# A change to a kernel

A Trainium2 kernel in raw Bass. Each change is traced through the code before it is run; then its result is given, and at the end why.

## The inputs

From the reference program:

~~~python
D_MODEL = 1024
BATCH = 1
SEQ = 256
DEPTH = 2
PLE_DIM = 256
HEAD_DIM = 128
MIX_WIDTH = D_MODEL
N_HEADS_A = MIX_WIDTH // (2 * HEAD_DIM)
A_QK_DIM = HEAD_DIM // 2
A_V_DIM = HEAD_DIM
N_HEADS_B = MIX_WIDTH // (2 * HEAD_DIM)
N_HEADS_C = MIX_WIDTH // HEAD_DIM
ROPE_THETA = 500000.0
ROPE_FRACTION = 4
QBLK = 128
DILATED_PATTERNS = ((128, 1), (512, 4), (2048, 16))
FORGET_BIAS_INIT = 2.0
RMS_EPS = 1e-6
N_EVEN = (DEPTH + 1) // 2
N_ODD = DEPTH // 2
A_QK_WIDTH = N_HEADS_A * 2 * A_QK_DIM
A_V_WIDTH = N_HEADS_A * A_V_DIM
B_WIDTH = N_HEADS_B * HEAD_DIM
EVEN_IN = 2 * A_QK_WIDTH + A_V_WIDTH + 3 * B_WIDTH + N_HEADS_B + MIX_WIDTH
ODD_IN = 4 * MIX_WIDTH
GRID_W = 64
CTX_LEN = 256
HEAD_DIM_2 = 64
A_HEADS = (D_MODEL // HEAD_DIM_2) // 2
A_KV_HEADS = 2
A_WIDTH = A_HEADS * HEAD_DIM_2
B_HEADS = (D_MODEL // HEAD_DIM_2) // 2
B_WIDTH_2 = B_HEADS * HEAD_DIM_2
DECAY_LORA = 64
ICLR_LORA = 64
GATE_LORA = 128
C_HEADS = D_MODEL // HEAD_DIM_2
C_KV_HEADS = 4
def setup_inputs(seed=0):
    out = dict(first_inputs(seed))
    for name, value in second_inputs(seed + 1).items():
        if name != "x":
            out[name + "_2"] = value
    return out
def setup_inputs(seed=0):
    import zlib
    import numpy as np
    out = dict(_drawn_inputs(seed))
    spreads = {}
    factors = {'norm_g': 4.308,
     'b_forget': 64.0,
     'qn_a': 8.0,
     'kn_a': 8.0,
     'qn_b': 8.0,
     'kn_b': 8.0,
     'lam_q1': 8.0,
     'lam_q2': 2.767,
     'subln_g': 8.0,
     'qn_c': 8.0,
     'kn_c': 8.0,
     'b_mod_2': 11.476,
     'q_gain_2': 64.0,
     'k_gain_2': 64.0,
     'rwkv_w2_2': 5.659,
     'rwkv_a0_2': 3.381,
     'rwkv_a2_2': 2.744,
     'rwkv_k_k_2': 64.0,
     'rwkv_k_a_2': 59.576,
     'rwkv_gn_w_2': 64.0,
     'rwkv_gn_b_2': 64.0,
     'sink_2': 177.449,
     'ctx_2': 5.187,
     'c_ctx_2': 5.608,
     'ffn_in_2': 4.73,
     'ffn_out_2': 4.756,
     'rwkv_r_k_2': 8.0,
     'odd_w_in_2': 8.0,
     'odd_w_out_2': 8.0}
    for name, (base, spread) in spreads.items():
        noise = np.random.default_rng([zlib.crc32(name.encode()), seed]).standard_normal(out[name].shape)
        drawn = base * np.exp(spread * noise) if base else spread * noise
        out[name] = __import__('jax').numpy.asarray(drawn.astype(out[name].dtype))
    for name, factor in factors.items():
        out[name] = (out[name] * factor).astype(out[name].dtype)
    return out
~~~

## The kernel

This version passes the check below. Parts that the changes do not touch are left out, as marked.

~~~python
from contextlib import ExitStack
import numpy as np
import concourse.bass as bass
from concourse import mybir
ALU = mybir.AluOpType
ACT = mybir.ActivationFunctionType
F32 = mybir.dt.float32
F32R = mybir.dt.float32r
I32 = mybir.dt.int32
AX_X = mybir.AxisListType.X
P = 128
D = 1024
KC = D // P
SEQ = 256
CTX = 256
TOK = SEQ + CTX
COLS = 256
TILE = KC * COLS
RING = 3
BANKS = 8
# ... lines 21 to 23 left out
D_FF = 2816
FFC = D_FF // P
C = 64
EPS = 1e-6
# ... lines 28 to 32 left out
LEVELS = 6
# ... lines 34 to 36 left out
    def __init__(self, scores, parts, outs, dst, bufs, mask=None, mask_at=0, sink=None, pad=None, minus=False):
        self.scores, self.parts, self.outs, self.dst, self.bufs = scores, parts, outs, dst, bufs
        self.mask, self.mask_at, self.sink, self.pad, self.minus = mask, mask_at, sink, pad, minus
        self.width = sum(width for _, _, width, _ in scores)
# ... lines 41 to 93 left out
        later, earlier = (b, a) if direction == 0 else (a, b)
# ... lines 95 to 118 left out
    "window": 4 * SEQ, "pad_log": 2, "sel": 4 * SEQ, "wkv_masks": 2 * N_MASKS * C, "eye64": C, "reset": TOK,
}
# ... lines 121 to 127 stand in the diff
def columns(widths):
    at, out = 0, {}
# ... lines 130 to 134 left out
    for layer in range(2):
# ... lines 136 to 175 left out
        self.slot, self.taken = 0, 0
# ... lines 177 to 182 left out
FF_OUT_PARTS = [(0, 8), (8, 8), (16, 6)]
# ... lines 184 to 189 left out
    halves = [("v", tile, m, j) for j, tile in enumerate(mixer["v"]) for m in range(2)]
# ... lines 191 to 203 left out
        for what, later in (("rope", 12), ("stat", 10), ("root", 11), ("square", 9)):
# ... lines 205 to 225 left out
    for at, item in enumerate(main + [("none", 0)]):
        yield item
        for what, later in places:
# ... lines 229 to 238 left out
        self.flat, self.tok, self.gain, self.dim, self.scale, self.rope = flat, tok, gain, dim, scale, rope
# ... lines 240 to 251 left out
        for kind, tile, m, _ in mixer_halves(layer):
# ... lines 253 to 275 left out
        self.kind, self.tile, self.m, self.k0, self.nk, self.c = kind, tile, m, k0, nk, c
def ffn_halves(order, n):
    halves = []
    for at, (name, which, j) in enumerate(order):
# ... lines 280 to 287 left out
    halves = []
    for name, j in BLENDS[layer]:
        at = order.index((name, 0, j))
# ... lines 291 to 300 left out
    at = order.index(("w_out_2e", 0, 0))
# ... lines 302 to 305 left out
    def next(self):
        self.n += 1
        return (self.n - 1) % BANKS, (self.n - 1) // BANKS
# ... lines 309 to 312 left out
        before = self.seen.get(name, 0)
        self.seen[name] = before + more
        return before
def build(nc, ins, out):
    order = weight_order()
    with ExitStack() as ctx:
        def sb(name, shape, dt=F32, stack=ctx):
            return stack.enter_context(nc.sbuf_tensor(name, shape, dt))
        sems = {}
        def sem(name):
            if name not in sems:
                sems[name] = ctx.enter_context(nc.semaphore(name))
            return sems[name]
        psum = [ctx.enter_context(nc.psum_tensor(f"bank{b}", [P, 512], F32)) for b in range(BANKS)]
        bank_full = [sem(f"bank_full{b}") for b in range(BANKS)]
        bank_free = [sem(f"bank_free{b}") for b in range(BANKS)]
        slot_loaded = [sem(f"slot_loaded{r}") for r in range(RING)]
        x = sb("x", [P, KC, TOK])
        with ExitStack() as own:
            hn = sb("hn", [P, KC, TOK], F32, own)
        w_hi = sb("w_hi", [P, SPLITS, KC, P], F32R)
        w_lo = sb("w_lo", [P, SPLITS, KC, P], F32R)
        ring = [sb(f"ring{r}", [P, TILE]) for r in range(RING)]
# ... lines 336 to 341 left out
        c_silu = sb("c_silu", [P, 2, D])
        rstd = sb("rstd", [P, TOK])
# ... lines 344 to 346 left out
        ms2 = sb("ms2", [P, 2, TOK])
# ... lines 348 to 355 left out
        def param(name, k=0, n=1):
            a, _ = par_at[name]
            return par[:, a + k:a + k + n]
# ... lines 359 to 391 left out
        ph5 = phase("ffn", {n: ([P, k, TOK], F32R) for n, k in (("x_hi", KC), ("x_lo", KC), ("h_hi", FFC), ("h_lo", FFC))})
# ... lines 393 to 395 left out
        parts_of = [blend_halves(order, layer) for layer in range(2)]
        parts_out = out_halves(order)
        def split_half(n):
            if n < SPLITS:
                chunks = slice(FFC - 2 * (SPLITS - n), FFC - 2 * (SPLITS - n) + 2)
                return [ph5[name][:, chunks, :].rearrange("p c (k m) -> p (c k) m", m=P) for name in ("h_hi", "h_lo")]
            return w_hi[:, n % SPLITS], w_lo[:, n % SPLITS]
        def last_half(n):
            s = n % LAST_SPLITS
            return [ph5[name][:, 4 * s:4 * s + 4, SEQ:TOK].rearrange("p c (k m) -> p c k m", m=P) for name in ("h_hi", "h_lo")]
        def mixed_half(layer):
            return lambda n: (mixed[layer]["w_hi"][:, n % SPLITS], mixed[layer]["w_lo"][:, n % SPLITS])
# ... lines 408 to 652 left out
        def _(pool):
# ... lines 654 to 661 left out
        def _(pe):
            turns, tally = Turns(), Tally()
            tile_no = [0]
# ... lines 665 to 670 left out
            def take_bank():
                b, use = turns.next()
                if use:
                    pe.wait_ge(bank_free[b], use)
                return psum[b], bank_full[b]
            done_tiles, last_product = [0], [0]
            def take_tile():
                n = tile_no[0]
                tile_no[0] += 1
                if done_tiles[0]:
                    b, use = last_product[0] % BANKS, last_product[0] // BANKS
                    pe.wait_ge(bank_full[b], use + 1)
                    pe.nop().then_inc(sem("tile_used"), done_tiles[0])
                    done_tiles[0] = 0
                pe.wait_ge(slot_loaded[n % RING], 16 * (n // RING + 1))
                return ring[n % RING]
            def release_tile():
                done_tiles[0] += 1
                last_product[0] = turns.n - 1
            def first(mm):
                if done_tiles[0]:
                    mm.then_inc(sem("tile_used"), done_tiles[0])
                    done_tiles[0] = 0
            def start():
# ... lines 695 to 697 left out
            def sum_squares(c, tok):
                if c == 0:
                    sums.append(take_bank())
                    sums_base[0] = tally("squares", KC)
                bank, full = sums[-1]
                pe.wait_ge(sem("squares"), sums_base[0] + c + 1)
                mm = pe.matmul(bank[:, 0:tok], ones, squares[c % 4][:, 0:tok], start=c == 0, stop=c == KC - 1)
                if c < 4:
                    mm.then_inc(sem("square_taken"), 1)
                elif c == KC - 1:
                    mm.then_inc(full, 1)
            sums, sums_base = [], [0]
# ... lines 710 to 719 left out
            def wait_normed(kc):
                pe.wait_ge(sem("normed"), tally.seen.get("normed", 0) - KC + kc + 1)
# ... lines 722 to 724 left out
            def project(name, layer, tok):
                o = ph4["o"] if layer else ph2["o"]
                for c in range(KC):
                    m = c % 2
# ... lines 729 to 735 stand in the diff
                            first(mm)
# ... lines 737 to 747 stand in the diff
                    pe.wait_ge(sem("w_split"), b_w + c + 1)
                    tile_no[0] = h.tile + 1
                    if h.m == 1:
# ... lines 751 to 757 stand in the diff
                        mm = pe.matmul(bank[:, 0:tok], high[:, kc, :], hi, start=kc == 0, stop=False)
                        if kc == 0:
                            first(mm)
                        mm = pe.matmul(bank[:, 0:tok], high[:, kc, :], lo, start=False, stop=False)
                        if kc == 0 and c > 0:
# ... lines 763 to 773 stand in the diff
                steps = blend_steps(layer)
# ... lines 775 to 785 stand in the diff
                    high, low = mixed_half(layer)(n)
                    for kc in range(KC):
                        wait_normed(kc)
                        hi, lo = mixed[layer]["x_hi"][:, kc, :], mixed[layer]["x_lo"][:, kc, :]
# ... lines 790 to 792 left out
                        mm = pe.matmul(bank[:, :], high[:, kc, :], lo, start=False, stop=False)
                        if kc == 0 and n > 0:
                            mm.then_inc(sem("w_used"), 1)
# ... lines 796 to 828 stand in the diff
                        norms(what, i)
                    elif what == "unit":
                        if i < len(units):
                            pe.wait_ge(sem("heads_roped"), b_r + blend_needs(layer, i))
                        if i == 3:
                            b, use = held["v"]
                            pe.wait_ge(bank_free[b], use + 1)
# ... lines 836 to 856 left out
            def attention(us):
                n = len(us)
                b_p, b_t = tally("p_ready", n), tally("pT_ready", n)
                def step(i):
                    if i < n:
                        u = us[i]
                        bank, full = take_bank()
                        at = 0
# ... lines 865 to 941 left out
            def leave(layer):
# ... lines 943 to 972 left out
                for c in range(KC):
# ... lines 974 to 977 left out
                    for kc in range(KC):
                        if c == 0:
                            b, use = added[kc]
                            pe.wait_ge(bank_free[b], use + 1)
# ... lines 982 to 988 left out
                    if c >= 2:
                        sum_squares(c - 2, (SEQ, TOK)[layer])
                for c in (KC - 2, KC - 1):
                    sum_squares(c, (SEQ, TOK)[layer])
# ... lines 993 to 999 stand in the diff
                        release_tile()
                    if h.kind != "out" or h.k0 == 0:
                        if h.kind == "out" and h.m == 1:
                            second = take_bank()
                        else:
                            bank, full = take_bank()
                            if h.kind == "out":
# ... lines 1007 to 1025 stand in the diff
                        mm = pe.matmul(bank[:, 0:tok], w_high, lo, start=False, stop=False)
                        if kc == 0 and n > 0:
                            mm.then_inc(sem("w_used"), 1)
# ... lines 1029 to 1043 stand in the diff
                def rates(w, d, part):
                    rows, cols = by_head(d), (slice(0, TOK), half_cols[1], half_cols[0])[part]
                    for m in range(4):
# ... lines 1047 to 1059 left out
                def read(what, hf, g):
# ... lines 1061 to 1225 left out
        def _(act):
# ... lines 1227 to 1229 left out
            def link(ins):
                chain[0] += 1
                ins.then_inc(sem("act_step"), 1)
                act.wait_ge(sem("act_step"), chain[0])
            def full_bank():
                b, use = turns.next()
                act.wait_ge(bank_full[b], use + 1)
                return psum[b], bank_free[b]
            def wait_read(free):
                act.wait_ge(free, (turns.n - 1) // BANKS + 1)
            def start():
# ... lines 1241 to 1243 left out
                act.wait_ge(sem("params_in"), 16)
                bank, free = full_bank()
                nc.scalar.activation(lam[:, 2:4], bank[:, 0:2], ACT.Exp).then_inc(free, 1)
                other_table()
                act.wait_ge(sem("c_in"), 16)
                nc.scalar.activation(c_silu[:], c_silu[:], ACT.Silu).then_inc(sem("c_silu_ready"), 1)
# ... lines 1250 to 1256 stand in the diff
            def project_parts(tok):
                used = tally("w_used", KC - 1)
                act.dma_start(c_silu[:], ins["c"]).then_inc(sem("c_in"), 16)
                split_high(parts_out, 0, used, mixed_half(0), 0)
                for kc in range(KC):
                    nc.scalar.activation(ph2["x_hi"][:, kc, 0:tok], ph2["o"][:, kc, 0:tok], ACT.Copy).then_inc(sem("o_hi_ready"), 1)
                split_high(parts_out, 1, used, mixed_half(0), 0)
                came = []
                for c in range(KC):
# ... lines 1266 to 1272 stand in the diff
                        act.wait_ge(bank_free[b], use + 1)
                        square(c - 1, tok)
# ... lines 1275 to 1283 stand in the diff
                norms, (scores, _) = head_norms(blend_steps(layer)), attention(units)
                def dense(n):
# ... lines 1286 to 1292 left out
                    if layer:
                        nc.scalar.activation(ph4["q"][:, h.c, :], bank[:, :], ACT.Copy,
                                             scale=1.0 if h.c >= 8 else 0.125).then_inc(free, 1)
# ... lines 1296 to 1298 left out
                def values():
                    for half in range(2 if layer else 1):
                        bank, free = full_bank()
                        v = ph4["v"][:, 2 * half:2 * half + 2, :] if layer else ph2["v"][:, :, :]
                        nc.scalar.activation(v.rearrange("p t c -> p (t c)"), bank[:, :], ACT.Copy).then_inc(free, 1)
# ... lines 1304 to 1332 left out
            def exp_and_ln():
                if table[0] != "natural_log_exp_and_others":
                    table[0] = "natural_log_exp_and_others"
# ... lines 1336 to 1342 stand in the diff
                link(nc.scalar.activation(r, v, ACT.Ln))
                nc.scalar.activation(r, r, ACT.Exp, scale=-0.5).then_inc(sem("root_ready"), 1)
            def square(c, tok):
                if c >= 4:
                    act.wait_ge(sem("square_taken"), taken[0] + c - 3)
# ... lines 1348 to 1350 left out
            taken = [0]
            def split_high(halves, n, used, place=split_half, private=SPLITS):
                h = halves[n]
                act.wait_ge(slot_loaded[h.tile % RING], 16 * (h.tile // RING + 1))
                if n >= SPLITS + private:
                    act.wait_ge(sem("w_used"), used + n - SPLITS + 1)
                nc.scalar.activation(place(n)[0][:, 0:h.nk, :], raw_half(h), ACT.Copy).then_inc(sem("w_hi_ready"), 1)
            def split_high_last(halves, n, used):
                h = halves[n]
                act.wait_ge(slot_loaded[h.tile % RING], 16 * (h.tile // RING + 1))
                if n >= LAST_SPLITS:
                    act.wait_ge(sem("w_used"), used + n - LAST_SPLITS + 1)
                nc.scalar.activation(last_half(n)[0][:, 0:h.nk // 2], raw_last(h), ACT.Copy).then_inc(sem("w_hi_ready"), 1)
            def norm_stage(kind, which, tok, summed):
                exp_and_ln()
                if not summed:
# ... lines 1367 to 1373 stand in the diff
                            split_high_last(halves_of[3], n, 0)
                        else:
# ... lines 1376 to 1382 stand in the diff
                    for kc in range(KC):
                        act.wait_ge(sem("x_scaled"), b + kc + 1)
                        for k in range(tok // SEQ):
                            cols = slice(k * SEQ, (k + 1) * SEQ)
                            last = nc.scalar.activation(hn[:, kc, cols], hn[:, kc, cols], ACT.Identity,
                                                        scale=modv[:, layer, v + 1, kc, k:k + 1],
                                                        bias=modv[:, layer, v, kc, k:k + 1])
                        link(last)
                        x_hi = (ph5 if kind == "split" else mixed[layer])["x_hi"]
                        nc.scalar.activation(x_hi[:, kc, 0:tok], hn[:, kc, 0:tok], ACT.Copy).then_inc(sem("x_hi_ready"), 1)
# ... lines 1393 to 1408 left out
            def attention(us):
# ... lines 1410 to 1412 left out
                def step(i):
# ... lines 1414 to 1421 left out
                    if i < n:
# ... lines 1423 to 1425 left out
                        for k in range(u.parts):
                            last = nc.scalar.activation(u.bufs["p"][:, i % 3, k * w:(k + 1) * w], psum[b][:, k * w:(k + 1) * w], ACT.Exp,
# ... lines 1428 to 1500 left out
            def leave(layer):
# ... lines 1502 to 1508 left out
                def embedded(c):
                    act.wait_ge(sem("x_embedded"), b_x + c + 1)
                    if c >= 4:
                        act.wait_ge(sem("square_taken"), taken[0] + c - 3)
# ... lines 1513 to 1515 left out
                    nc.scalar.activation(squares[c % 4][:, 0:SEQ], hn[:, c, 0:SEQ], ACT.Square).then_inc(sem("squares"), 1)
                    if c == KC - 1:
# ... lines 1518 to 1528 stand in the diff
            def ffn(layer, which, tok):
                halves = halves_of[2 * layer + which]
# ... lines 1531 to 1533 left out
                def updated(h):
                    b, use = pair_of[h.c // 2][h.m]
                    act.wait_ge(bank_free[b], use + 1)
                    square(h.c, tok)
                pair_of = {}
                for n, h in enumerate(halves):
# ... lines 1540 to 1544 left out
                    if h.kind == "gate":
                        bank, free = full_bank()
                        nc.scalar.activation(ffn_gate[:, h.c % 2, 0:tok], bank[:, 0:tok], ACT.Silu).then_inc(sem("gate_ready"), 1)
                        act.wait_ge(sem("gate_ready"), b_g + h.c + 1)
                        act.nop().then_inc(free, 1)
                    elif h.kind == "up":
                        turns.next()
                        act.wait_ge(sem("product_ready"), b_p + h.c + 1)
                        nc.scalar.activation(ph5["h_hi"][:, h.c, 0:tok], ffn_hidden[:, h.c % 2, 0:tok],
                                             ACT.Copy).then_inc(sem("hidden_hi"), 1)
# ... lines 1555 to 1561 stand in the diff
                        updated(before)
                updated(h)
            def load_two():
                act.dma_start(ph2["const"][:], ins["two"]).then_inc(sem("two_in"), 16)
                act.dma_start(ph2["small"][:], ins["small_two"]).then_inc(sem("two_in"), 16)
            def load_window():
                act.dma_start(ph4["const"][:], ins["win"]).then_inc(sem("window_in"), 16)
            def recurrence():
                def rates(w, d, part):
                    other_table()
                    for m in range(4):
                        bank, free = full_bank()
                        if w == "w2" and d == 0:
                            last = nc.scalar.activation(ph3["lw"][:, m, :], bank[:, :], ACT.Sigmoid, bias=param("w0", m))
                        elif w == "w2":
                            for hf in (1, 0):
                                last = nc.scalar.activation(sig1[hf][:, m, :], bank[:, half_cols[hf]], ACT.Sigmoid, bias=param("w0", 4 + m))
                        else:
                            hf = 2 - part
                            last = nc.scalar.activation(rate[d][hf][:, m, :], bank[:, half_cols[hf]], ACT.Sigmoid, bias=param("a0", 4 * d + m))
# ... lines 1582 to 1601 left out
                def read(what, hf, g):
# ... lines 1603 to 1687 left out
        def _(dve):
# ... lines 1689 to 1691 left out
            def link(ins):
                chain[0] += 1
                ins.then_inc(sem("dve_step"), 1)
                dve.wait_ge(sem("dve_step"), chain[0])
            def full_bank():
                b, use = turns.next()
                dve.wait_ge(bank_full[b], use + 1)
                return psum[b], bank_free[b]
# ... lines 1700 to 1707 left out
                        dve.wait_ge(sem("c_silu_ready"), 2 if t else 1)
# ... lines 1709 to 1725 left out
            def start():
# ... lines 1727 to 1729 left out
                dve.wait_ge(bank_free[b], use + 1)
                link(V.tensor_tensor(lam[:, 4:5], lam[:, 3:4], lam[:, 2:3], ALU.subtract))
                link(V.tensor_scalar(lam[:, 5:6], lam[:, 4:5], -LAM_INIT, None, ALU.add))
                for k, (name, by) in enumerate((("qn_a", 64 ** -0.5), ("qn_b", 128 ** -0.5), ("qn_c", 128 ** -0.5),
                                                ("q_gain", 64 ** -0.5), ("subln", 1.0 - LAM_INIT))):
                    link(V.tensor_scalar(gains[:, k:k + 1], param(name), by, None, ALU.mult))
# ... lines 1736 to 1754 stand in the diff
            sums = []
            split_base = [0]
            def split_low(halves, n, place=split_half):
                h = halves[n]
                if n == 0:
                    split_base[0] = tally("w_hi_ready", len(halves))
                dve.wait_ge(sem("w_hi_ready"), split_base[0] + n + 1)
                high, low = place(n)
                V.tensor_tensor(low[:, 0:h.nk, :], raw_half(h), high[:, 0:h.nk, :].bitcast(F32),
                                ALU.subtract).then_inc(sem("w_split"), 1)
            def split_low_last(halves, n):
# ... lines 1766 to 1769 left out
                high, low = last_half(n)
                V.tensor_tensor(low[:, 0:h.nk // 2], raw_last(h), high[:, 0:h.nk // 2].bitcast(F32),
                                ALU.subtract).then_inc(sem("w_split"), 1)
            def norm(kind, which, tok, summed=None):
# ... lines 1774 to 1787 stand in the diff
                    to = ph5 if kind == "split" else mixed[which[0]]
                    V.tensor_tensor(to["x_lo"][:, kc, 0:tok], hn[:, kc, 0:tok], to["x_hi"][:, kc, 0:tok].bitcast(F32),
                                    ALU.subtract).then_inc(sem("normed"), 1)
# ... lines 1791 to 1806 stand in the diff
                b3 = bank[:, :].rearrange("p (s t) -> p s t", s=2)
                d3 = rec_chunks[c].rearrange("p (s t) -> p s t", s=2)
# ... lines 1809 to 1811 left out
                V.scalar_tensor_tensor(d3[:, :, 0:SEQ - 1], b3[:, :, 1:SEQ], param("mu", 15 + c),
                                       d3[:, :, 0:SEQ - 1], ALU.mult, ALU.add).then_inc(free, 1)
# ... lines 1814 to 1824 left out
                    V.tensor_tensor(ph2["x_lo"][:, kc, 0:tok], ph2["o"][:, kc, 0:tok], ph2["x_hi"][:, kc, 0:tok].bitcast(F32),
                                    ALU.subtract).then_inc(sem("o_split"), 1)
# ... lines 1827 to 1834 left out
            def blend(layer):
# ... lines 1836 to 1838 left out
                for what, i in blend_order(layer):
# ... lines 1840 to 1846 left out
                    elif what == "values":
                        for half in range(2 if layer else 1):
                            turns.next()
# ... lines 1850 to 1855 stand in the diff
                parts = [(0, slice(0, SEQ)), (1, slice(SEQ, TOK))][:tok // SEQ]
                for k, cols in parts:
                    last = V.scalar_tensor_tensor(x[:, c, cols], bank[:, cols], modv[:, layer, v, c, k:k + 1],
                                                  x[:, c, cols], ALU.mult, ALU.add)
                last.then_inc(free, 1)
# ... lines 1861 to 2028 left out
            def ffn(layer, which, tok):
# ... lines 2030 to 2035 left out
                for n, h in enumerate(halves):
# ... lines 2037 to 2050 left out
                    elif h.kind == "up":
# ... lines 2052 to 2056 left out
                        dve.nop().then_inc(free, 1)
                    else:
# ... lines 2059 to 2062 left out
                        if h.k0 + h.nk == FFC:
                            b, use = pair[h.m]
# ... lines 2065 to 2076 stand in the diff
                def sums(d, hf, n):
                    cols = half_cols[hf]
                    inc, exc, sig = (ph3["rt"][:, :, cols], ph3["kt"][:, :, cols], ph3["lw"][:, :, cols]) if d == 0 else (inc1, exc1, sig1[hf])
# ... lines 2080 to 2082 left out
                    elif d == 0:
                        link(V.tensor_tensor(exc, inc, sig, ALU.subtract))
                        dve.nop().then_inc(sem("logs"), 1)
# ... lines 2086 to 2113 left out
                def bonus_in(hf):
                    cols = half_cols[hf]
                    for m in range(4):
                        last = V.scalar_tensor_tensor(bonus_of[hf][:, m, :], ph3["r"][:, m, cols], param("r_k", m), ph3["k"][:, m, cols],
# ... lines 2118 to 2249 left out
def _cols(v):
    return np.asarray(v).reshape(-1, P).T
# ... lines 2252 to 2258 left out
def _by_head(order, width=64):
    return np.concatenate([np.arange(h * width, (h + 1) * width) for h in order])
def _lay_out(i):
# ... lines 2262 to 2276 left out
    for n, (name, a, j) in enumerate(order):
# ... lines 2278 to 2283 left out
        elif name == "ffn_out":
            k0, nk = FF_OUT_PARTS[j[0]]
# ... lines 2286 to 2294 left out
    params = {
# ... lines 2296 to 2300 left out
        "b_mod": _cols(f["b_mod_2"].reshape(-1)), "mu": _cols(f["rwkv_mu_2"][0].reshape(-1)),
        "w0": _cols(f["rwkv_w0_2"][0].reshape(-1)), "a0": _cols(f["rwkv_a0_2"][0].reshape(-1)),
# ... lines 2303 to 2309 stand in the diff
    small_one += [_feature_major(f["p"][k, 0]).reshape(P, -1) for k in range(2)]
    small_two = [f["rwkv_w2_2"][0].reshape(P, -1), f["rwkv_a2_2"][0].reshape(P, -1), f["rwkv_g2_2"][0]]
# ... lines 2312 to 2334 left out
~~~

## The check

Each version is built for the chip and then run in the instruction-level simulator with its race detector on. The run must end, and the outputs must be finite and agree with the reference within bounds. A version can fail by a data race, a semaphore race, a deadlock, NaN or inf, wrong values, a read of memory that it has not written, or a refusal by the build. The simulator fills memory that was never written with NaN and refuses most reads of bytes that still belong to an earlier tile.

## Change 1, to the kernel above

~~~diff
--- before.py
+++ after.py
@@ -121,7 +121,7 @@
 PARAMS = {
     "norm_g": 16, "qn_a": 1, "kn_a": 1, "qn_b": 1, "kn_b": 1, "qn_c": 1, "kn_c": 1, "subln": 1,
     "lam": 4, "b_forget": 1, "b_mod": 144, "mu": 30, "w0": 8, "a0": 8, "k_k": 4, "k_a": 4,
-    "r_k": 4, "gn_w": 4, "gn_b": 4, "q_gain": 1, "k_gain": 1, "sink": 16, "final": 8,
+    "r_k": 4, "gn_w": 4, "gn_b": 4, "q_gain": 1, "k_gain": 1, "sink": 16, "final": 8, "eps": 1,
 }
 SMALL_ONE = {"w_f": KC * 4, "p0": 2 * SEQ, "p1": 2 * SEQ}
 SMALL_TWO = {"w2": 512, "a2": 512, "g2": 512}
@@ -729,7 +729,12 @@
                     if m == 0:
                         w = take_tile()
                     bank, full = take_bank()
+                    if m == 1 and c > 1:
+                        sum_squares(c - 3, tok)
+                        sum_squares(c - 2, tok)
                     for kc in range(KC):
+                        if c == KC - 1 and kc == KC - 2:
+                            sum_squares(KC - 2, tok)
                         mm = pe.matmul(bank[:, 0:tok], w[:, kc * COLS + m * P:kc * COLS + (m + 1) * P],
                                        o[:, kc, 0:tok], start=kc == 0, stop=kc == KC - 1)
                         if kc == 0:
@@ -737,11 +742,7 @@
                     mm.then_inc(full, 1)
                     if m == 1:
                         release_tile()
-                        if c > 1:
-                            sum_squares(c - 3, tok)
-                            sum_squares(c - 2, tok)
-                for c in (KC - 2, KC - 1):
-                    sum_squares(c, tok)
+                sum_squares(KC - 1, tok)
             def project_parts(tok):
                 b_w, b_o = tally("w_split", KC), tally("o_split", KC)
                 for c, h in enumerate(parts_out):
@@ -751,7 +752,12 @@
                         release_tile()
                     bank, full = take_bank()
                     high, low = mixed_half(0)(c)
+                    if h.m == 1 and c > 1:
+                        sum_squares(c - 3, tok)
+                        sum_squares(c - 2, tok)
                     for kc in range(KC):
+                        if c == KC - 1 and kc == KC - 2:
+                            sum_squares(KC - 2, tok)
                         if c == 0:
                             pe.wait_ge(sem("o_split"), b_o + kc + 1)
                         hi, lo = ph2["x_hi"][:, kc, 0:tok], ph2["x_lo"][:, kc, 0:tok]
@@ -763,11 +769,7 @@
                             mm.then_inc(sem("w_used"), 1)
                         mm = pe.matmul(bank[:, 0:tok], low[:, kc, :], hi, start=False, stop=kc == KC - 1)
                     mm.then_inc(full, 1)
-                    if h.m == 1 and c > 1:
-                        sum_squares(c - 3, tok)
-                        sum_squares(c - 2, tok)
-                for c in (KC - 2, KC - 1):
-                    sum_squares(c, tok)
+                sum_squares(KC - 1, tok)
             def blend(layer):
                 halves, units = parts_of[layer], blend_units(layer)
                 b_w = tally("w_split", len(halves))
@@ -775,11 +777,33 @@
                 norms, scores = head_norms(steps), attention(units)
                 b_r = tally("heads_roped", sum(st.rope is not None for st in steps))
                 held = {}
+                def k_and_values():
+                    pe.wait_ge(sem("w_split"), b_w + 1)
+                    tile_no[0] = halves[0].tile + 1
+                    w = ring[halves[0].tile % RING]
+                    high, low = mixed_half(layer)(0)
+                    (bank, full), (v_bank, v_full) = take_bank(), take_bank()
+                    held["v"] = (turns.n - 1) % BANKS, (turns.n - 1) // BANKS
+                    for kc in range(KC):
+                        wait_normed(kc)
+                        hi, lo = mixed[layer]["x_hi"][:, kc, :], mixed[layer]["x_lo"][:, kc, :]
+                        mm = pe.matmul(bank[:, :], high[:, kc, :], hi, start=kc == 0, stop=False)
+                        if kc == 0:
+                            first(mm)
+                        pe.matmul(bank[:, :], high[:, kc, :], lo, start=False, stop=False)
+                        mm = pe.matmul(bank[:, :], low[:, kc, :], hi, start=False, stop=kc == KC - 1)
+                        if kc == KC - 1:
+                            mm.then_inc(full, 1)
+                        for t in range(4):
+                            mm = pe.matmul(v_bank[:, t * P:(t + 1) * P], hn[:, kc, t * P:(t + 1) * P], w[:, kc * COLS + P:(kc + 1) * COLS],
+                                           start=kc == 0 and t == 0, stop=kc == KC - 1, skip_group_check=True)
+                    mm.then_inc(v_full, 1)
+                    release_tile()
                 def dense(n):
                     h = halves[n]
                     pe.wait_ge(sem("w_split"), b_w + n + 1)
                     tile_no[0] = h.tile + 1
-                    if h.kind != "k" and (h is halves[-1] or halves[n + 1].tile != h.tile):
+                    if (h is halves[-1] or halves[n + 1].tile != h.tile):
                         release_tile()
                     bank, full = take_bank()
                     held[h.kind, h.c] = (turns.n - 1) % BANKS, (turns.n - 1) // BANKS
@@ -796,33 +820,32 @@
                         mm = pe.matmul(bank[:, :], low[:, kc, :], hi, start=False, stop=kc == KC - 1)
                     mm.then_inc(full, 1)
                 def values():
-                    if layer:
-                        w, c0, width = take_tile(), 0, COLS
-                    else:
-                        at = halves[0].tile
-                        pe.wait_ge(slot_loaded[at % RING], 16 * (at // RING + 1))
-                        w, c0, width = ring[at % RING], P, P
-                    per_bank = 512 // width
-                    for t in range(4):
-                        if t % per_bank == 0:
-                            bank, full = take_bank()
-                            held["v"] = (turns.n - 1) % BANKS, (turns.n - 1) // BANKS
-                        to = bank[:, t % per_bank * width:(t % per_bank + 1) * width]
-                        for kc in range(KC):
-                            wait_normed(kc)
-                            mm = pe.matmul(to, hn[:, kc, t * P:(t + 1) * P],
-                                           w[:, kc * COLS + c0:kc * COLS + c0 + width], start=kc == 0, stop=kc == KC - 1)
+                    w = take_tile()
+                    taken = [take_bank() for _ in range(2)]
+                    held["v"] = (turns.n - 1) % BANKS, (turns.n - 1) // BANKS
+                    for kc in range(KC):
+                        wait_normed(kc)
+                        for t in range(4):
+                            bank, full = taken[t // 2]
+                            mm = pe.matmul(bank[:, t % 2 * COLS:(t % 2 + 1) * COLS], hn[:, kc, t * P:(t + 1) * P],
+                                           w[:, kc * COLS:(kc + 1) * COLS], start=kc == 0 and t % 2 == 0, stop=kc == KC - 1,
+                                           skip_group_check=True)
                             if t == 0 and kc == 0:
                                 first(mm)
-                        if t % per_bank == per_bank - 1:
-                            mm.then_inc(full, 1)
+                            if t % 2 and kc == KC - 1:
+                                mm.then_inc(full, 1)
                     release_tile()
                 for what, i in blend_order(layer):
-                    if what == "half":
+                    if (what, i, layer) == ("half", 0, 0):
+                        k_and_values()
+                    elif what == "half":
                         dense(i)
                     elif what == "values":
-                        values()
+                        if layer:
+                            values()
                     elif what in ("stat", "rope"):
+                        if (what, i) == ("rope", 0):
+                            pe.wait_ge(sem("window_in" if layer else "two_in"), 16 if layer else 32)
                         if layer:
                             b, use = held["q", (8, 9, 0, 1, 2, 3, 4, 5, 6, 7)[i]]
                             pe.wait_ge(bank_free[b], use + 1)
@@ -993,7 +1016,32 @@
             def ffn(layer, which, tok):
                 halves = halves_of[2 * layer + which]
                 b_h, b_w = tally("hidden", FFC), tally("w_split", len(halves))
+                last_ffn = layer == 1 and which == 1
+                def parts(n, kc):
+                    return (t[:, kc // 2, kc % 2, :] if last_ffn else t[:, kc, :] for t in (last_half(n) if last_ffn else split_half(n)))
+                taken = [take_bank(), take_bank()]
+                for kc in range(KC):
+                    wait_normed(kc)
+                    hi, lo = ph5["x_hi"][:, kc, 0:tok], ph5["x_lo"][:, kc, 0:tok]
+                    for n, (bank, full) in enumerate(taken):
+                        if kc == 0:
+                            pe.wait_ge(sem("w_split"), b_w + n + 1)
+                            tile_no[0] = halves[n].tile + 1
+                            if n:
+                                release_tile()
+                        w_high, w_low = parts(n, kc)
+                        mm = pe.matmul(bank[:, 0:tok], w_high, hi, start=kc == 0, stop=False)
+                        if kc == 0:
+                            first(mm)
+                        mm = pe.matmul(bank[:, 0:tok], w_high, lo, start=False, stop=False)
+                        if n and kc == KC - 1:
+                            mm.then_inc(sem("w_used"), 1)
+                        mm = pe.matmul(bank[:, 0:tok], w_low, hi, start=False, stop=kc == KC - 1)
+                        if kc == KC - 1:
+                            mm.then_inc(full, 1)
                 for n, h in enumerate(halves):
+                    if n < 2:
+                        continue
                     pe.wait_ge(sem("w_split"), b_w + n + 1)
                     tile_no[0] = h.tile + 1
                     if h.m == 1:
@@ -1007,19 +1055,21 @@
                                 lead = bank, full
                     if h.kind == "out":
                         bank, full = second if h.m else lead
-                    last_ffn = layer == 1 and which == 1
-                    high, low = last_half(n) if last_ffn else split_half(n)
+                    summing = h.kind == "out" and h.k0 + h.nk == FFC and h.m == 1 and h.c > 1
+                    if summing:
+                        sum_squares(h.c - 3, tok)
+                        sum_squares(h.c - 2, tok)
                     for kc in range(h.nk):
                         k = h.k0 + kc
-                        w_high, w_low = (t[:, kc // 2, kc % 2, :] if last_ffn else t[:, kc, :] for t in (high, low))
+                        if summing and h.c == KC - 1 and kc == h.nk - 2:
+                            sum_squares(KC - 2, tok)
+                        w_high, w_low = parts(n, kc)
                         if h.kind == "out":
                             hi, lo, last = ph5["h_hi"][:, k, 0:tok], ph5["h_lo"][:, k, 0:tok], k == FFC - 1
                             if h.c == 0:
                                 pe.wait_ge(sem("hidden"), b_h + k + 1)
                         else:
                             hi, lo, last = ph5["x_hi"][:, kc, 0:tok], ph5["x_lo"][:, kc, 0:tok], kc == KC - 1
-                            if n == 0:
-                                wait_normed(kc)
                         mm = pe.matmul(bank[:, 0:tok], w_high, hi, start=k == 0, stop=False)
                         if kc == 0:
                             first(mm)
@@ -1029,15 +1079,11 @@
                         mm = pe.matmul(bank[:, 0:tok], w_low, hi, start=False, stop=last)
                     if last:
                         mm.then_inc(full, 1)
-                    if h.kind == "out" and last and h.m == 1 and h.c > 1:
-                        for c in (h.c - 3, h.c - 2):
-                            sum_squares(c, tok)
-                for c in (KC - 2, KC - 1):
-                    sum_squares(c, tok)
+                sum_squares(KC - 1, tok)
             def load_two():
-                pe.wait_ge(sem("two_in"), 32)
+                pass
             def load_window():
-                pe.wait_ge(sem("window_in"), 16)
+                pass
             def recurrence():
                 def two(t):
                     return t.rearrange("p (k t) -> p k t", k=2)
@@ -1250,7 +1296,9 @@
             def project(name, layer, tok):
                 for c in range(KC):
                     if c == 4:
-                        turns.next()
+                        sums.append(turns.next())
+                    if c == KC - 2:
+                        exp_and_ln()
                     b, use = turns.next()
                     act.wait_ge(bank_free[b], use + 1)
                     square(c, tok)
@@ -1266,7 +1314,12 @@
                     if 2 <= c + 1 < KC:
                         split_high(parts_out, c + 1, used, mixed_half(0), 0)
                     if c == 4:
-                        turns.next()
+                        sums.append(turns.next())
+                    if c == 5:
+                        other_table()
+                        act.wait_ge(sem("c_in"), 32)
+                        nc.scalar.activation(c_silu[:], c_silu[:], ACT.Silu).then_inc(sem("c_silu_ready"), 1)
+                        exp_and_ln()
                     came.append(turns.next())
                     if c:
                         b, use = came[c - 1]
@@ -1275,9 +1328,6 @@
                 b, use = came[KC - 1]
                 act.wait_ge(bank_free[b], use + 1)
                 square(KC - 1, tok)
-                other_table()
-                act.wait_ge(sem("c_in"), 32)
-                nc.scalar.activation(c_silu[:], c_silu[:], ACT.Silu).then_inc(sem("c_silu_ready"), 1)
             def blend(layer):
                 halves, units = parts_of[layer], blend_units(layer)
                 used = tally("w_used", len(halves) - 1)
@@ -1336,7 +1386,12 @@
                     act.preload_act_table_set(table[0])
             def other_table():
                 table[0] = None
-            roots = [0]
+            roots, sums = [0], []
+            def root_of_sums(r, tok):
+                b, use = sums[-1]
+                act.wait_ge(bank_full[b], use + 1)
+                link(nc.scalar.activation(r, psum[b][:, 0:tok], ACT.Ln, scale=1.0 / D, bias=param("eps")))
+                nc.scalar.activation(r, r, ACT.Exp, scale=-0.5).then_inc(sem("root_ready"), 1)
             def root(r, v):
                 roots[0] += 1
                 act.wait_ge(sem("mean_ready"), roots[0])
@@ -1367,7 +1422,9 @@
                     for kc in range(KC):
                         act.wait_ge(sem(f"x_in{kc // 2}"), 16)
                         nc.scalar.activation(hn[:, kc, 0:tok], x[:, kc, 0:tok], ACT.Square).then_inc(sem("squares"), 1)
-                    turns.next()
+                    sums.append(turns.next())
+                    act.wait_ge(sem("params_in"), 16)
+                root_of_sums(rstd[:, 0:tok], tok)
                 if kind == "split":
                     for n in range(SPLITS):
                         if which == (1, 6):
@@ -1376,7 +1433,6 @@
                             split_high(halves_of[2 * which[0] + (which[1] > 0)], n, 0)
                 if kind == "mixed":
                     split_high(parts_of[which[0]], 0, 0, mixed_half(which[0]), 0)
-                root(rstd[:, 0:tok], ms2[:, 0, 0:tok])
                 if kind in ("split", "mixed"):
                     layer, v = which
                     b = tally("x_scaled", KC)
@@ -1518,11 +1574,13 @@
                         taken[0] += 4
                 for c in range(KC):
                     if c == 3:
-                        turns.next()
+                        sums.append(turns.next())
                     bank, free = full_bank()
                     if c >= 2:
                         act.wait_ge(sem("gate_used"), b_u + c - 1)
                     nc.scalar.activation(ph1["gate"][:, c % 2, :], bank[:, 0:SEQ], ACT.Sigmoid).then_inc(free, 1)
+                    if c == KC - 1:
+                        exp_and_ln()
                     if c:
                         embedded(c - 1)
                 embedded(KC - 1)
@@ -1555,7 +1613,9 @@
                     else:
                         if h.k0 == 0 and h.m == 0:
                             if h.c == 4:
-                                turns.next()
+                                sums.append(turns.next())
+                            if h.c == KC - 2:
+                                exp_and_ln()
                             pair_of[h.c // 2] = [turns.next(), turns.next()]
                     before = halves[n - 1]
                     if n and before.kind == "out" and before.k0 + before.nk == FFC:
@@ -1736,19 +1796,20 @@
             GAIN = {"qn_a": gains[:, 0:1], "qn_b": gains[:, 1:2], "qn_c": gains[:, 2:3], "q_gain": gains[:, 3:4],
                     "subln": gains[:, 4:5], "kn_a": param("kn_a"), "kn_b": param("kn_b"), "kn_c": param("kn_c"), "k_gain": param("k_gain"), "unit": ones[:, 0:1]}
             roots = [0]
-            def mean(v, tok, scale, eps_value, taken=None):
-                if taken is None:
-                    bank, free = full_bank()
-                else:
-                    b, use = taken
-                    dve.wait_ge(bank_full[b], use + 1)
-                    bank, free = psum[b], bank_free[b]
+            def mean(v, tok, scale, eps_value):
+                bank, free = full_bank()
                 link(V.tensor_scalar(v, bank[:, 0:tok], scale, eps_value, ALU.mult, ALU.add))
                 dve.nop().then_inc(free, 1)
                 dve.nop().then_inc(sem("mean_ready"), 1)
-            def refine(r, v):
+            def mean_of_sums(v, tok):
+                b, use = sums[-1]
+                dve.wait_ge(bank_full[b], use + 1)
+                link(V.tensor_scalar(v, psum[b][:, 0:tok], 1.0 / D, EPS, ALU.mult, ALU.add))
+            def refine(r, v, read=None):
                 roots[0] += 1
                 dve.wait_ge(sem("root_ready"), roots[0])
+                if read is not None:
+                    dve.nop().then_inc(read, 1)
                 link(V.tensor_tensor(v, v, r, ALU.mult))
                 link(V.scalar_tensor_tensor(v, v, -0.5, r, ALU.mult, ALU.mult))
                 link(V.scalar_tensor_tensor(r, v, 1.5, r, ALU.add, ALU.mult))
@@ -1774,14 +1835,12 @@
                 summed = kind != "gain" if summed is None else summed
                 if not summed:
                     dve.wait_ge(sem("params_in"), 16)
-                mean(ms2[:, 0, 0:tok], tok, 1.0 / D, EPS, sums[-1] if summed else None)
+                    sums.append(turns.next())
+                mean_of_sums(ms2[:, 0, 0:tok], tok)
+                refine(rstd[:, 0:tok], ms2[:, 0, 0:tok], bank_free[sums[-1][0]])
                 if kind == "split":
                     halves = halves_of[2 * which[0] + (which[1] > 0)]
                     split = split_low_last if which == (1, 6) else split_low
-                    split(halves, 0)
-                if kind == "mixed":
-                    split_low(parts_of[which[0]], 0, mixed_half(which[0]))
-                refine(rstd[:, 0:tok], ms2[:, 0, 0:tok])
                 b_hi = tally("x_hi_ready", KC) if kind in ("split", "mixed") else 0
                 def low_part(kc):
                     dve.wait_ge(sem("x_hi_ready"), b_hi + kc + 1)
@@ -1791,16 +1850,19 @@
                 for kc in range(KC):
                     if kind in ("split", "mixed"):
                         V.tensor_tensor(hn[:, kc, 0:tok], x[:, kc, 0:tok], rstd[:, 0:tok], ALU.mult).then_inc(sem("x_scaled"), 1)
-                        if kind == "split" and kc == 1:
+                        if kc == 0 and kind == "mixed":
+                            split_low(parts_of[which[0]], 0, mixed_half(which[0]))
+                        elif kc == 0:
+                            split(halves, 0)
+                        elif kc == 2 and kind == "split":
                             split(halves, 1)
-                        if kc >= 2:
-                            low_part(kc - 2)
+                        if kc:
+                            low_part(kc - 1)
                     else:
                         g = param("norm_g", 8 * which + kc) if kind == "gain" else param("final", kc)
                         V.scalar_tensor_tensor(hn[:, kc, 0:tok], x[:, kc, 0:tok], g, rstd[:, 0:tok],
                                                ALU.mult, ALU.mult).then_inc(sem("normed"), 1)
                 if kind in ("split", "mixed"):
-                    low_part(KC - 2)
                     low_part(KC - 1)
             def shift(c):
                 bank, free = full_bank()
@@ -1850,6 +1912,8 @@
                     elif what == "unit":
                         scores(i, before != "unit")
                     elif what != "none":
+                        if (what, i) == ("rope", 0):
+                            dve.wait_ge(sem("window_in" if layer else "two_in"), 16 if layer else 32)
                         norms(what, i)
                     before = what
             def gated_add(bank, free, layer, v, c, tok):
@@ -2065,12 +2129,11 @@
                             dve.wait_ge(bank_full[b], use + 1)
                             gated_add(psum[b], bank_free[b], layer, 2 if which == 0 else 8, h.c, tok)
             def load_two():
-                dve.wait_ge(sem("two_in"), 32)
                 link(V.tensor_tensor(keep[:], param("mu", 0, 15), param("mu", 15, 15), ALU.add))
                 link(V.tensor_scalar(keep[:], keep[:], -1.0, 1.0, ALU.mult, ALU.add))
                 link(V.tensor_scalar(less[:], param("k_a", 0, 4), -1.0, 1.0, ALU.mult, ALU.add))
             def load_window():
-                dve.wait_ge(sem("window_in"), 16)
+                pass
             def recurrence():
                 def two(t):
                     return t.rearrange("p (k t) -> p k t", k=2)
@@ -2303,7 +2366,7 @@
         "k_k": _cols(f["rwkv_k_k_2"][0]), "k_a": _cols(f["rwkv_k_a_2"][0]), "r_k": _cols(f["rwkv_r_k_2"][0].reshape(-1)),
         "gn_w": _cols(f["rwkv_gn_w_2"][0]), "gn_b": _cols(f["rwkv_gn_b_2"][0]),
         "q_gain": twice(f["q_gain_2"][0]), "k_gain": twice(f["k_gain_2"][0]),
-        "sink": np.broadcast_to(f["sink_2"][0][None], (P, 16)), "final": _cols(f["final_gain_2"]),
+        "sink": np.broadcast_to(f["sink_2"][0][None], (P, 16)), "final": _cols(f["final_gain_2"]), "eps": np.full((P, 1), EPS, np.float32),
     }
     assert all(params[n].shape[1] == w for n, w in PARAMS.items())
     small_one = [we[:, 3072:3076].reshape(KC, P, 4).transpose(1, 0, 2).reshape(P, -1)]
~~~

### Trace

1. Hunks in order.
- `PARAMS` and `params`: new one-column `eps`.
- PE `project`, `project_parts`: `sum_squares` moves ahead of, and into, later matmul groups.
- PE `blend`: `k_and_values` merges half 0 and the layer-0 values; `values` becomes kc-outer over two banks; `dense` drops its `h.kind != "k"` test; the `two_in`/`window_in` waits move to `("rope", 0)`.
- PE `ffn`: halves 0 and 1 interleave over kc; the sums move; the `load_*` waits go.
- ACT: `sums` records turns; `exp_and_ln` is called early; the second Silu moves to c == 5; `root_of_sums` reads PSUM.
- DVE: `mean_of_sums`, and `refine` with `read`; splits move after `refine`; low parts lag by one; the `load_*` waits move.

2. `eps`. Both dictionaries append it last, `np.full((P, 1), EPS)` is width 1, and the assert compares widths. The first reader is the ACT Ln in the unsummed norm. `act.wait_ge(sem("params_in"), 16)` now stands just before it, so the column is loaded. Growth is 4 bytes per partition. A [P,1] fp32 SBUF bias is a legal pointer operand.

3. `project`. At c=3: its bank is taken, then `sum_squares(0)` takes the sums bank, then square 1. At c=5: 2 and 3. At c=7: 4 and 5, then 6 at kc=6, and 7 after the loop. Does the bank order still match ACT? ACT calls `sums.append(turns.next())` at c == 4 before that turn, so the sums follow bank 3 on both sides.
Can square 6 hang? It needs bank 6, stopped and full before c=7 begins, DVE's update, and `square_taken` of 3, posted by sums 0 to 2. Square 7 needs 4, posted at c=5. No cycle. `sum_squares` keeps its own local `bank`, `full` and `mm`, so the outer names survive. `project_parts` has the same schedule.

4. The moved Silu. The DMA is issued at the head of `project_parts` and reaches `c_in` 32 alone. At c=5 ACT waits for it without needing PE, then resumes. `c_silu_ready` still reaches 2. `other_table()` then `exp_and_ln()` brackets it.

5. `k_and_values`. The v bank gets `start=kc == 0 and t == 0`. That matmul clears the written bits of the whole bank; t=1,2,3 at kc=0 find clear bits and overwrite; kc=1 to 7 accumulate. This is the idiom the Trainium skill's PSUM page gives for groups on disjoint columns. The k bank is another bank. Columns `kc * COLS + P:(kc + 1) * COLS` equal the old c0=P, width=P.
Is the raw tile loaded? The `w_split` wait follows DVE's split, which follows ACT's `slot_loaded` wait. `hn` is written before `x_hi`, which precedes `normed`. `release_tile` comes after the last product, and the next `first(mm)` posts it in PE order. Half 0 never posted `w_used`, so the count holds.
Turn order needs that nothing between half 0 and `values` in `blend_order` takes a bank turn; those lines are left out.

6. `values` in layer 1. Each bank starts once, at kc=0 with t=0 or t=2; t=1 and t=3 overwrite cleared columns. `full` is posted at t=1 and t=3 of kc=7. Two turns are taken in order, matching ACT's two `full_bank` calls.

7. Moved load waits. PE and DVE now wait at `("rope", 0)`, with the same values 32 and 16. DVE's `keep` and `less` read `param` only. Whether any `stat` before that rope reads the loaded constants lies in omitted lines.

8. `ffn`. Two banks are taken, for two gate halves, as before. At kc=0 PE waits for `normed` and w_split+1, multiplies half 0, then waits for w_split+2. DVE does split 0 at kc=0, low part 0 at kc=1, and split 1 at kc=2 before low part 1. None of these needs PE's half 1, so there is no cycle. `w_used` for n=1 is posted at kc=7 on the second product; half 0's last product was issued before it, and PE matmuls complete in order. So the first count still means half 0 is finished. `release_tile` is posted by the immediate `first(mm)`, after the split has consumed the raw tile.
Late sums: for c=7, final part, nk=6, `sum_squares(6)` stands at kc=4. Half c=6 of the same part has ended, and ACT's `updated(before)` runs before it waits on c=7. `sum_squares(0)` at c=3 still follows its pair's two banks and precedes pair 4.

9. Semaphore counts for roots. `mean_of_sums` posts no `mean_ready`, and `root_of_sums` waits for none, so ACT's `roots` counts only calls of `root`, paired with those of `mean`. Both root paths post `root_ready` once and every `refine` takes one. The sums bank is freed once, by `dve.nop().then_inc(read, 1)`, after the linked DVE read and after `root_ready`, hence after ACT's linked Ln. PE cannot overwrite it early.

10. `rstd` reuse. ACT now writes it after `bank_full` instead of after `mean_ready`. The full count follows all eight squares, which follow DVE updates later than the previous norm's reads; the earlier reads also posted `x_scaled` or `normed`. The write is ordered.

11. Both engines read `psum[b][:, 0:tok]` after the same `bank_full[b]` wait: ACT's Ln and DVE's `tensor_scalar`. Does anything order them? Nothing printed does. The bytes are only read, so no value depends on the order. On silicon, the PSUM page says reads against reads in one bank and quadrant collide. This is a real hazard; as a memory race it has no writer. It fails only where bank conflict is judged for two reads.

12. DVE norm tail. Low parts run at kc=1 to 7 for kc-1, then `low_part(KC - 1)`: eight in all. Split 0 follows `refine`, and ACT's split high part does not wait on DVE's scaled rows. ACT's order is root, splits, then `x_scaled`, so both sides proceed.

13. Weighing. Counts, turns, written bits and slot reuse agree wherever printed. The riskiest new access is the double read of the sums bank; its release after `root_ready` closes every write hazard, while the read-read bank conflict remains the chief danger. Second come the unseen `blend_order` and stat operands. The forecast is a narrow pass, with a bank conflict as the likeliest failure.

Verdict before the run: it passes the check (chance of passing: 57 in 100).

### Result

The version failed with a data race.

~~~text
PsumBankConflict: PSUM bank conflict (core 0): Activation READ(bank0) and the earlier DVE READ(bank0) both use PSUM bank 0, partitions 0-31, and nothing orders them: the earlier instruction is DVE instruction #1 and engine Activation is only synchronized with DVE instructions through #0.
Prior Instruction I-20011 : DVE TensorScalarPtr wait:S[bank_full0]>=1 out=[dt.float32@ms2_set:[[1024, 128], [1, 256]]] in=[dt.float32@bank0_set:[[512, 128], [1, 256]], 0.0009765625, 0.000001] op0=AluOpType.mult reverse0=False op1=AluOpType.add reverse1=False apply_transpose=False is_tensor_scalar_addr=False is_scalar_tensor_tensor=False is_tensor_tensor_scan=False negate_second_output=False  update:S[dve_step]++1
Current Instruction I-16227 : ACT Activation wait:S[bank_full0]>=1 out=[dt.float32@rstd_set:[[512, 128], [1, 256]]] in=[dt.float32@bank0_set:[[512, 128], [1, 256]], dt.float32@par_set+264:[[265, 128], [1, 1]], 0.0009765625, 0] func=ActivationFunctionType.Ln  update:S[act_step]++1
~~~

## Trying a fix

Step 11 found it: in the first norm, ACT's Ln (I-16227) and DVE's `tensor_scalar` (I-20011) both read bank 0 on `bank_full0` >= 1 alone. DVE must wait for the Ln; ACT going first keeps `root_of_sums` independent of DVE. All norms share both functions.

~~~diff
--- before.py
+++ after.py
@@ -1392,4 +1392,5 @@
                 act.wait_ge(bank_full[b], use + 1)
                 link(nc.scalar.activation(r, psum[b][:, 0:tok], ACT.Ln, scale=1.0 / D, bias=param("eps")))
+                act.nop().then_inc(sem("sums_logged"), 1)
                 nc.scalar.activation(r, r, ACT.Exp, scale=-0.5).then_inc(sem("root_ready"), 1)
             def root(r, v):
@@ -1805,4 +1806,5 @@
                 b, use = sums[-1]
                 dve.wait_ge(bank_full[b], use + 1)
+                dve.wait_ge(sem("sums_logged"), tally("sums_logged", 1) + 1)
                 link(V.tensor_scalar(v, psum[b][:, 0:tok], 1.0 / D, EPS, ALU.mult, ALU.add))
             def refine(r, v, read=None):
~~~

`link` waits for the Ln before the nop posts `sums_logged`, so DVE's read follows ACT's. Each norm posts one count and takes one. DVE's next instructions already waited for `root_ready`, which follows the same Ln, so no new cycle arises. The added semaphore is one more of a limited number. The larger risk is a hidden second fault: constants read by a `stat` before `("rope", 0)`, or the unseen `blend_order`. Chance of passing: 73 in 100.

The patched version deadlocked.

~~~text
DeadlockException: Deadlock detected!
simulate(): machine quiescent with 9 timeline(s) still parked — deadlock:
  Core 0: PE waits for an instruction of its own.
  Core 0: PE is stuck at I-14398 (EventSemaphore, just before kernel.py:738): bank_full0 (Sem100) is 107 and must be >= 108. PE I-14450 (Matmult, kernel.py:704) would add 1, but comes 43 instructions after this wait, on the same engine; 7 more instructions would add to it.
  Core 0: SP is stuck at I-415 (DMACopy, kernel.py:651): tile_used (Sem127) is 174 and must be >= 175. PE I-14398 (EventSemaphore, just before kernel.py:738) would add 1, but PE is stuck at it; 36 more instructions would add to it.
[cut]
~~~

### A second try, on top of the first

The bank conflict is gone; the run reaches a second fault of change 1. PE is stuck at the wait that `take_tile` makes in `project`, just before line 738. It waits on the bank recorded by `release_tile`, `turns.n - 1`. At c=3 `sum_squares(0)` now takes the sums bank after the product's bank and before the release, so the sums turn is recorded. At c=4 `take_tile` needs that bank's `bank_full0` 108 while it is 107; the `sum_squares` matmul I-14450 (line 704) would post it, but sum 7 stands after the loop. Hence `tile_used` stays 174 and SP waits for 175. The rest is cut. The repair must record the product's own turn, keeping the early sums. `project_parts` and `ffn` release before their sums and post at `first(mm)`.

~~~diff
--- before.py
+++ after.py
@@ -685,7 +685,7 @@
                 pe.wait_ge(slot_loaded[n % RING], 16 * (n // RING + 1))
                 return ring[n % RING]
-            def release_tile():
+            def release_tile(product=None):
                 done_tiles[0] += 1
-                last_product[0] = turns.n - 1
+                last_product[0] = turns.n - 1 if product is None else product
             def first(mm):
                 if done_tiles[0]:
@@ -730,4 +730,5 @@
                         w = take_tile()
                     bank, full = take_bank()
+                    product = turns.n - 1
                     if m == 1 and c > 1:
                         sum_squares(c - 3, tok)
@@ -742,5 +743,5 @@
                     mm.then_inc(full, 1)
                     if m == 1:
-                        release_tile()
+                        release_tile(product)
                 sum_squares(KC - 1, tok)
             def project_parts(tok):
~~~

At c=3 the release now names product 3's bank, whose last matmul posts `bank_full` before c=4 begins, so `take_tile` can post `tile_used` and SP continues. The tile's last read is that product, so the slot is not refilled early. At c=5 and c=7 the recorded turn is unchanged, and no bank or semaphore is added. The remaining risk is what follows this point, likely the last `ffn` with its own split buffers and the final norm. Chance of passing: 84 in 100.

The patched version passed the check.

The runs confirm both cures: the first ended the bank conflict, the second the deadlock. The patched version was not run on a chip. It gives up only DVE's sums-bank read alongside ACT's Ln. "All norms share both functions" is too wide: `mean` and `root` stay for the head norms, whose calls lie in left-out lines. "DVE must wait" is too strong: either order would separate the reads, though only this one was run. The printed lines show no further place to mend; the left-out lines cannot be judged here, and hunks were not tested alone.

## Why change 1 failed

The Trainium skill's PSUM page decides the first fault: two engines need an order on one bank and quadrant, reads included. Before the change only DVE read the sums bank; `root` took `ms2` after `mean_ready`. The second rule: the turn that `take_tile` waits on must be filled no earlier than the tile's last product and ahead of that wait in PE's own order; `project` formerly released before its sums.

On silicon that page measured such reads as `PSUM_COLLISION` with mostly wrong data. The failing version was not run on a chip.

The trace in hindsight. Step 11 found the pair, called it a real hazard and set against that a true remark: "as a memory race it has no writer". It left open whether the check judges two reads; the page that the step cites makes no exception for them. The two identical `bank_full[b]` waits showed before the run that nothing orders them. Step 13 names the conflict as the chief danger and still forecasts a pass.

Step 3's "No cycle" is also false, as the second run showed. The step followed the order of banks and squares but not `turns.n - 1` in `release_tile`, which the moved sums change. The conflict in an earlier norm had hidden this hang. Step 13's claim that turns and slot reuse agree wherever printed is therefore false too.

To carry over. When a change lets a second engine read or write a PSUM bank, look for an order by semaphores between the two accesses wherever they share a quadrant, two reads included: a common wait on the producer does not order them. When a call that takes a bank moves ahead of code that uses `turns.n - 1`, recount which turn that names.
